# A change to a kernel

A Trainium2 kernel in raw Bass. Each change is traced through the code before it is run; then its result is given, and at the end why.

## The inputs

From the reference program:

~~~python
D_MODEL = 1024
BATCH = 1
SEQ = 256
DEPTH = 2
GRID_W = 64
CTX_LEN = 256
N_MIXERS = 4
N_MOD = 9
D_FF = 2816
NORM_EPS = 1e-6
POOL_WINDOWS = (2, 4, 8, 16)
POOL_GROUP = D_MODEL // len(POOL_WINDOWS)
CONV_WIDTH = 31
SHORT_CONV_WIDTH = 3
RET_HEADS = 8
RET_DK_HEAD = D_MODEL // RET_HEADS
RET_DV_HEAD = 2 * RET_DK_HEAD
RET_DK = RET_HEADS * RET_DK_HEAD
RET_DV = RET_HEADS * RET_DV_HEAD
RET_CHUNK = 128
ROPE_BASE = 10000.0
ROPE_SEQ_PAIRS = RET_DK_HEAD // 8
ROPE_GRID_PAIRS = (RET_DK_HEAD // 2 - ROPE_SEQ_PAIRS) // 2
LN2 = math.log(2.0)
N_POOL_LAYERS = (DEPTH + N_MIXERS - 1) // N_MIXERS
N_CONV_LAYERS = (DEPTH + N_MIXERS - 2) // N_MIXERS
N_RET_LAYERS = (DEPTH + N_MIXERS - 3) // N_MIXERS
N_SC_LAYERS = DEPTH // N_MIXERS
CTX_LAST_LAYER = DEPTH - 1 - (DEPTH - 3) % N_MIXERS
kernel_name = 'hybrid_interleaved_diffusion_backbone'
_drawn_inputs = setup_inputs
def setup_inputs(seed: int = 0) -> dict:
    key = jax.random.key(seed)
    ks = jax.random.split(key, 25)
    D = D_MODEL
    def nrm(k, shape, scale):
        return jax.random.normal(k, shape, jnp.float32) * scale
    base_log_eps = -(5.0 + jnp.arange(RET_HEADS, dtype=jnp.float32)) * LN2
    return {
        'x': nrm(ks[0], (BATCH, SEQ, D), 1.0),
        'c': nrm(ks[1], (BATCH, D), 1.0),
        'ctx': nrm(ks[2], (BATCH, CTX_LEN, D), 1.0),
        'c_ctx': nrm(ks[3], (D,), 1.0),
        'mod_w': nrm(ks[4], (DEPTH, D, N_MOD * D), 0.5 * D ** -0.5),
        'mod_b': nrm(ks[5], (DEPTH, N_MOD * D), 0.02),
        'norm_g': 1.0 + nrm(ks[6], (DEPTH, 3, D), 0.05),
        'final_g': 1.0 + nrm(ks[7], (D,), 0.05),
        'ffn_w_gate': nrm(ks[8], (DEPTH, 2, D, D_FF), D ** -0.5),
        'ffn_w_up': nrm(ks[9], (DEPTH, 2, D, D_FF), D ** -0.5),
        'ffn_w_down': nrm(ks[10], (DEPTH, 2, D_FF, D), D_FF ** -0.5),
        'pool_w': nrm(ks[11], (N_POOL_LAYERS, len(POOL_WINDOWS), POOL_GROUP, POOL_GROUP), POOL_GROUP ** -0.5),
        'pool_scale': 1.0 + nrm(ks[12], (N_POOL_LAYERS, D), 0.1),
        'conv_w_in': nrm(ks[13], (N_CONV_LAYERS, D, 2 * D), D ** -0.5),
        'conv_dw': nrm(ks[14], (N_CONV_LAYERS, CONV_WIDTH, D), CONV_WIDTH ** -0.5),
        'conv_ln_g': 1.0 + nrm(ks[15], (N_CONV_LAYERS, D), 0.05),
        'conv_ln_b': nrm(ks[16], (N_CONV_LAYERS, D), 0.02),
        'conv_w_out': nrm(ks[17], (N_CONV_LAYERS, D, D), D ** -0.5),
        'ret_w_in': nrm(ks[18], (N_RET_LAYERS, D, 2 * RET_DK + 2 * RET_DV), D ** -0.5),
        'ret_log_eps': base_log_eps[None, None, :] + nrm(ks[19], (N_RET_LAYERS, 2, RET_HEADS), 0.1),
        'ret_gn_g': 1.0 + nrm(ks[20], (N_RET_LAYERS, RET_DV), 0.05),
        'ret_w_out': nrm(ks[21], (N_RET_LAYERS, RET_DV, D), RET_DV ** -0.5),
        'sc_w_in': nrm(ks[22], (N_SC_LAYERS, D, 3 * D), D ** -0.5),
        'sc_conv': nrm(ks[23], (N_SC_LAYERS, SHORT_CONV_WIDTH, D), SHORT_CONV_WIDTH ** -0.5),
        'sc_w_out': nrm(ks[24], (N_SC_LAYERS, D, D), D ** -0.5),
    }
def setup_inputs(seed=0):
    import zlib
    import numpy as np
    out = dict(_drawn_inputs(seed))
    spreads = {}
    factors = {'conv_ln_g': 5.436, 'conv_ln_b': 8.0}
    for name, (base, spread) in spreads.items():
        noise = np.random.default_rng([zlib.crc32(name.encode()), seed]).standard_normal(out[name].shape)
        drawn = base * np.exp(spread * noise) if base else spread * noise
        out[name] = __import__('jax').numpy.asarray(drawn.astype(out[name].dtype))
    for name, factor in factors.items():
        out[name] = (out[name] * factor).astype(out[name].dtype)
    return out
~~~

## The kernel

This version passes the check below. Parts that the changes do not touch are left out, as marked.

~~~python
from contextlib import ExitStack
import concourse.bass as bass
from concourse import mybir
ALU = mybir.AluOpType
AX = mybir.AxisListType
ACT = mybir.ActivationFunctionType
F32 = mybir.dt.float32
F32R = mybir.dt.float32r
P = 128
EPS = 1e-6
POOL_WINDOWS = (2, 4, 8, 16)
PAD = 15
MOD_COLS = 512
BLK = 256
SUB = BLK // P
DIAG_SLOTS = 8
SQ = 32
CONV_TILES_ON_PE = (5, 6, 7)
def backbone_kernel(nc, x, c, mod_w, mod_b, norm_g, final_g, ffn_w_gate, ffn_w_up, ffn_w_down,
                    pool_w, pool_scale, conv_w_in, conv_dw, conv_ln_g, conv_ln_b, conv_w_out, out):
    _, L, D = x.shape
    DEPTH, _, _, FF = ffn_w_gate.shape
    TAPS = conv_dw.shape[1]
    KT = D // P
    NB = FF // BLK
    NC = D // BLK
    PAIRS = KT // 2
    N_MOD = mod_w.shape[2] // D
    MOD_UNITS = N_MOD * D // MOD_COLS
    MOD_SUB = MOD_COLS // P
    WIDTH = L + 2 * PAD
    LOOPS = (NB - 3) // 2
    assert DEPTH == 2 and L == 256 and KT == 8 and NB == 11 and NC == 4 and TAPS == 2 * PAD + 1
    assert MOD_UNITS == 18
    G0 = [0, NB + 1, 2 * NB + 1, 3 * NB + 1 + NC]
    U0 = [0, NB, 2 * NB, 3 * NB + NC]
    D0 = [0, NB, 2 * NB, 3 * NB + NC]
    GC, UC, DC = 3 * NB + 1, 3 * NB, 3 * NB
    MOD_PRE = 4
    MOD_AT = [5, 16, 26, None]
    MOD_LAST = [NB - 1, NB - 2, NB - 2, -1]
    MOD_GROUPS = [(0, 4), (4, 15), (15, 16), (16, 26), (26, 36)]
    D_LAST = D0[3] + NB - 2
    NORM_G, FINAL_G = 0, DEPTH * 3 * KT
    POOL_SC, LN_G, LN_B, C_COL = (FINAL_G + (j + 1) * KT for j in range(4))
    MOD_B = C_COL + KT
    DW = MOD_B + DEPTH * N_MOD * KT
    N_COLS = DW + TAPS * KT
    with ExitStack() as ctx:
        def sb(name, shape, dt=F32):
            return ctx.enter_context(nc.sbuf_tensor(name, shape, dt))
        def psum(name, shape):
            return ctx.enter_context(nc.psum_tensor(name, shape, F32))
        def sem(name):
            return ctx.enter_context(nc.semaphore(name))
        g_raw, u_raw = sb("g_raw", [P, 2, KT, BLK]), sb("u_raw", [P, 2, KT, BLK])
        d_raw = sb("d_raw", [P, 2, SUB, D])
        g_hi, g_lo = sb("g_hi", [P, 2, KT, BLK], F32R), sb("g_lo", [P, 2, KT, BLK], F32R)
# ... lines 59 to 62 left out
        wide = sb("wide", [P, KT, WIDTH])
        h_hi, h_lo = sb("h_hi", [P, KT, L], F32R), sb("h_lo", [P, KT, L], F32R)
        a_hi, a_lo = sb("a_hi", [P, 2, SUB, L], F32R), sb("a_lo", [P, 2, SUB, L], F32R)
        scr = sb("scr", [P, 2048])
        cols = sb("cols", [P, N_COLS])
        mcol = sb("mcol", [P, DEPTH * N_MOD * KT])
        acc = sb("acc", [P, MOD_COLS])
        turned = sb("turned", [P, MOD_COLS])
        part = sb("part", [P, DEPTH * MOD_UNITS, MOD_COLS // SQ])
        gather = sb("gather", [P, 2 * P - SQ])
        csilu = sb("csilu", [P, KT])
        coef = sb("coef", [P, KT])
        gcoef = sb("gcoef", [P, KT])
        edge = sb("edge", [P, len(POOL_WINDOWS), 2, max(POOL_WINDOWS) // 2])
        eps = sb("eps", [P, 1])
        mean_w = sb("mean_w", [P, P])
        ident = sb("ident", [P, P])
        x_rows = d_raw[:, 1]
        out_rows = d_raw[:, D_LAST % 2]
        conv = m_raw[:].rearrange("p a k n -> p (a k n)")[:, 0:KT * L].rearrange("p (k t) -> p k t", k=KT)
        vec_rows = scr[:, 0:5 * P].rearrange("p (r n) -> p r n", r=5)
        gated = scr[:, 0:512]
        prod = scr[:, 512:1024]
        sq = [scr[:, 512 * j:512 * (j + 1)] for j in range(2)]
        root, rstd = scr[:, 1024:1280], scr[:, 1280:1536]
        scaled = [scr[:, 1536 + 256 * j:1792 + 256 * j] for j in range(2)]
        run_sum = [scr[:, 544 * j:544 * (j + 1)].rearrange("p (k t) -> p k t", k=2) for j in range(2)]
        diag = scr[:, 1024:1024 + DIAG_SLOTS * P].rearrange("p (s n) -> p s n", s=DIAG_SLOTS)
        ps_g, ps_u, ps_mod, ps_stat = (psum(n, [P, 512]) for n in ("ps_g", "ps_u", "ps_mod", "ps_stat"))
        ps_d = psum("ps_d", [P, PAIRS, 512])
        CONV_BANK = dict(zip(CONV_TILES_ON_PE, (3, 2, 0)))
# ... lines 94 to 99 left out
        acc_step, turned_ready, part_ready = sem("acc_step"), sem("turned_ready"), sem("part_ready")
        reduced, mcol_ready = sem("reduced"), sem("mcol_ready")
        gated_ready, prod_ready, a_hi_ready, a_lo_ready = (
            sem("gated_ready"), sem("prod_ready"), sem("a_hi_ready"), sem("a_lo_ready"))
        bank_ready, x_ready, sq_ready, stat_step = sem("bank_ready"), sem("x_ready"), sem("sq_ready"), sem("stat_step")
        root_ready, rstd_ready, coef_ready = sem("root_ready"), sem("rstd_ready"), sem("coef_ready")
        scaled_ready, operand_ready, h_hi_ready, h_lo_ready = (
            sem("scaled_ready"), sem("operand_ready"), sem("h_hi_ready"), sem("h_lo_ready"))
        consts_ready, consts_step, xt_ready, cols_psum, cols_ready, csilu_ready = (
            sem("consts_ready"), sem("consts_step"), sem("xt_ready"), sem("cols_psum"),
            sem("cols_ready"), sem("csilu_ready"))
        edge_step, pool_in, pool_step = sem("edge_step"), sem("pool_in"), sem("pool_step")
        glu_gate_ready, glu_ready, tap_step, diag_ready, diag_used, conv_ready = (
            sem("glu_gate_ready"), sem("glu_ready"), sem("tap_step"), sem("diag_ready"), sem("diag_used"),
            sem("conv_ready"))
# ... lines 115 to 125 left out
        NORM_OF_STAGE = [0, 1, 2, 3, 4, 6, 7]
        LN_NORM = 5
        FFN_STAGE = [0, 2, 3, 5]
        FFN_LAYER = [0, 0, 1, 1]
        CONSTS = 3 + 2 * len(POOL_WINDOWS) + 1
        half_dw = TAPS * KT // 2
        dw_rows = conv_dw.rearrange("l w (k n) -> (l w k) n", n=P)
        vec_loads = [
# ... lines 134 to 142 left out
        VEC_LOADS = len(vec_loads)
        def mod_at(layer, k):
            return (layer * N_MOD + k) * KT
        def unit_at(v):
            first, last = MOD_AT[1], MOD_AT[1] + NB - 2
            return first if v == last else v + 1 if first <= v < last else v
        def f32(ap):
            return ap.bitcast(F32)
# ... lines 151 to 153 left out
            def load_g(n, i, src):
                if n >= 2:
                    sp.wait_ge(s_g_lo, n - 1 + 2 * i)
                else:
                    sp.wait_ge(acc_step, 4 * (3 + n))
                sp.dma_start(g_raw[:, n % 2], src).then_inc(g_in[n % 2], 16)
            def load_u(n, i, src):
                if n >= 2:
                    sp.wait_ge(s_u_lo, n - 1 + 2 * i)
                else:
                    sp.wait_ge(acc_step, 4 * (5 + n))
                sp.dma_start(u_raw[:, n % 2], src).then_inc(u_in[n % 2], 16)
            def load_d(n, i, src):
                if n >= 2:
                    sp.wait_ge(s_d_lo, n - 1 + 2 * i)
                elif n == 1:
                    sp.wait_ge(xt_ready, PAIRS)
                sp.dma_start(d_raw[:, n % 2], src).then_inc(d_in[n % 2], 16)
# ... lines 172 to 186 left out
            def ffn_g(f, b, i=0):
                load_g(G0[f] + b, i, gate_v[FFN_LAYER[f], f % 2, :, :, bass.ds(b * BLK + i * (2 * BLK), BLK)])
            def ffn_u(f, b, i=0):
                load_u(U0[f] + b, i, up_v[FFN_LAYER[f], f % 2, :, :, bass.ds(b * BLK + i * (2 * BLK), BLK)])
            def ffn_d(f, b, i=0):
                load_d(D0[f] + b, i, down_v[FFN_LAYER[f], f % 2, :, bass.ds(b * SUB + i * (2 * SUB), SUB), :])
            def conv_g(b):
                load_g(GC + b, 0, conv_in_v[0, :, :, b * BLK:(b + 1) * BLK])
            def conv_u(b):
                load_u(UC + b, 0, conv_in_v[0, :, :, D + b * BLK:D + (b + 1) * BLK])
            def conv_d(b):
                load_d(DC + b, 0, conv_out_v[0, :, b * SUB:(b + 1) * SUB, :])
            def steady(f, b, i=0):
                ffn_g(f, b + 2, i)
                ffn_u(f, b + 2, i)
                ffn_d(f, b + 1, i)
                if b <= MOD_LAST[f]:
                    load_mod(MOD_AT[f] + b, i)
            def middle(f):
                steady(f, 0)
                with sp.Fori(0, LOOPS) as i:
                    steady(f, 1, i)
                    steady(f, 2, i)
# ... lines 210 to 265 left out
        def _(pool):
            nc.gpsimd.memset(ident[:], 0.0).then_inc(consts_step, 1)
            pool.wait_ge(consts_step, 1)
            nc.gpsimd.affine_select(out=ident[:], in_=ident[:], compare_op=ALU.not_equal, fill=1.0, base=0,
                                    pattern=[[-1, P]], channel_multiplier=1).then_inc(consts_ready, 1)
            nc.gpsimd.memset(mean_w[:], 1.0 / D).then_inc(consts_ready, 1)
            nc.gpsimd.memset(gather[:], 0.0).then_inc(consts_step, 1)
            for b in range(P // SQ):
                pool.wait_ge(consts_step, 2 + b)
                nc.gpsimd.affine_select(out=gather[:, P - SQ:P], in_=gather[:, P - SQ:P], compare_op=ALU.not_equal,
                                        fill=1.0, base=-SQ * b, pattern=[[-1, SQ]],
                                        channel_multiplier=1).then_inc(consts_step, 1)
            nc.gpsimd.memset(eps[:], EPS).then_inc(consts_ready, 1)
            nc.gpsimd.memset(edge[:], 1.0).then_inc(consts_step, 1)
            pool.wait_ge(consts_step, 3 + P // SQ)
            for g, w in enumerate(POOL_WINDOWS):
                nc.gpsimd.iota(edge[:, g, 0, 0:w // 2], pattern=[[1, w // 2]], base=w // 2, channel_multiplier=0,
                               allow_small_or_imprecise_dtypes=True).then_inc(consts_ready, 1)
                nc.gpsimd.iota(edge[:, g, 1, 0:w // 2], pattern=[[-1, w // 2]], base=w, channel_multiplier=0,
                               allow_small_or_imprecise_dtypes=True).then_inc(consts_ready, 1)
            nc.gpsimd.memset(wide[:], 0.0).then_inc(consts_ready, 1)
        @block.scalar
        def _(act):
            def hi_g(n, i=0):
                act.wait_ge(g_in[n % 2], 16 * (n // 2 + 2) + 16 * i)
                if n >= 2:
                    act.wait_ge(gu_done, n - 1 + 2 * i)
                nc.scalar.activation(g_hi[:, n % 2], g_raw[:, n % 2], ACT.Copy).then_inc(s_g_hi, 1)
            def hi_u(n, i=0):
                act.wait_ge(u_in[n % 2], 16 * (n // 2 + 2) + 16 * i)
                if n >= 2:
                    act.wait_ge(gu_done, (n - 1 if n - 2 < NB else n) + 2 * i)
                nc.scalar.activation(u_hi[:, n % 2], u_raw[:, n % 2], ACT.Copy).then_inc(s_u_hi, 1)
            def hi_d(n, i=0):
                act.wait_ge(d_in[n % 2], 16 * (n // 2 + 1 + n % 2) + 16 * i)
                if n >= 2:
                    act.wait_ge(d_done, n - 1 + 2 * i)
                nc.scalar.activation(d_hi[:, n % 2], d_raw[:, n % 2], ACT.Copy).then_inc(s_d_hi, 1)
            def block_gate(f, b, i=0):
                e = NB * f + b
                act.wait_ge(gu_done, G0[f] + b + 1 + 2 * i)
                if e >= 1:
                    act.wait_ge(prod_ready, e + 2 * i)
                nc.scalar.activation(gated, ps_g[:], ACT.Silu).then_inc(gated_ready, 1)
            def block_hi(f, b, i=0):
                act.wait_ge(prod_ready, NB * f + b + 1 + 2 * i)
                if b >= 2:
                    act.wait_ge(d_done, D0[f] + b - 1 + 2 * i)
                nc.scalar.activation(a_hi[:, b % 2].rearrange("p j t -> p (j t)"), prod, ACT.Copy).then_inc(a_hi_ready, 1)
            def steady(f, b, i=0):
                block_gate(f, b, i)
                if b == 0:
                    block_hi(f, b, i)
                hi_g(G0[f] + b + 2, i)
                if b > 0:
                    block_hi(f, b, i)
                hi_u(U0[f] + b + 2, i)
                hi_d(D0[f] + b + 1, i)
            def middle(f):
                steady(f, 0)
                with act.Fori(0, LOOPS) as i:
                    steady(f, 1, i)
                    steady(f, 2, i)
            def norm_root(r, source, source_ready):
                nc.scalar.preload_act_table(ACT.Sqrt)
                for q in range(PAIRS):
                    act.wait_ge(*source_ready(q))
                    if q >= 2:
                        act.wait_ge(stat_step, PAIRS * r + q - 1)
                    nc.scalar.activation(sq[q % 2], source[:, 2 * q:2 * q + 2].rearrange("p k t -> p (k t)"),
                                         ACT.Square).then_inc(sq_ready, 1)
                act.wait_ge(stat_step, PAIRS * (r + 1))
                nc.scalar.activation(root, ps_stat[:, 0:L], ACT.Sqrt, bias=eps[:]).then_inc(root_ready, 1)
                nc.scalar.preload_act_table(ACT.Silu)
            def norm_tiles(r, shift):
                for k in range(KT):
                    act.wait_ge(scaled_ready, KT * r + k + 1)
                    ins = nc.scalar.activation(wide[:, k, PAD:PAD + L], scaled[k % 2], ACT.Identity,
                                               scale=coef[:, k:k + 1], bias=shift[:, k:k + 1])
                    if r == 1:
                        ins.then_inc(pool_in, 1)
                        continue
                    ins.then_inc(operand_ready, 1)
                    nc.scalar.activation(h_hi[:, k], scaled[k % 2], ACT.Identity,
                                         scale=coef[:, k:k + 1], bias=shift[:, k:k + 1]).then_inc(h_hi_ready, 1)
            def stage(s, layer, k):
                r = NORM_OF_STAGE[s]
                norm_root(r, xs, lambda q: (x_ready, PAIRS * s + q + 1))
                m = mod_at(layer, 3 * k)
                norm_tiles(r, mcol[:, m:m + KT])
            for dst, src in vec_loads[VEC_LOADS // 2:]:
                act.dma_start(dst, src).then_inc(vec_in, 16)
            nc.scalar.preload_act_table(ACT.Silu)
            act.wait_ge(cols_ready, 1)
# ... lines 360 to 374 left out
            block_hi(0, NB - 1)
            hi_g(NB + 1)
            stage(1, 0, 1)
            for k in range(KT):
                act.wait_ge(operand_ready, KT + k + 1)
                nc.scalar.activation(h_hi[:, k], wide[:, k, PAD:PAD + L], ACT.Copy).then_inc(h_hi_ready, 1)
            hi_u(NB + 1)
            hi_d(NB)
            norm_root(2, xs, lambda q: (x_ready, PAIRS * 2 + q + 1))
# ... lines 384 to 396 left out
            def diag_tap(upto):
                while n[0] < upto:
                    if n[0] >= DIAG_SLOTS:
                        act.wait_ge(diag_used, n[0] - DIAG_SLOTS + 1)
                    col = DW + n[0] % TAPS * KT + CONV_TILES_ON_PE[n[0] // TAPS]
                    nc.scalar.activation(diag[:, n[0] % DIAG_SLOTS], ident[:], ACT.Copy,
                                         scale=cols[:, col:col + 1]).then_inc(diag_ready, 1)
                    n[0] += 1
# ... lines 405 to 452 left out
        def _(dve):
            def lo_g(n, i=0):
                dve.wait_ge(s_g_hi, n + 1 + 2 * i)
                dve.tensor_tensor(g_lo[:, n % 2], g_raw[:, n % 2], f32(g_hi[:, n % 2]), ALU.subtract).then_inc(s_g_lo, 1)
            def lo_u(n, i=0):
                dve.wait_ge(s_u_hi, n + 1 + 2 * i)
                dve.tensor_tensor(u_lo[:, n % 2], u_raw[:, n % 2], f32(u_hi[:, n % 2]), ALU.subtract).then_inc(s_u_lo, 1)
            def lo_d(n, i=0):
                dve.wait_ge(s_d_hi, n + 1 + 2 * i)
                dve.tensor_tensor(d_lo[:, n % 2], d_raw[:, n % 2], f32(d_hi[:, n % 2]), ALU.subtract).then_inc(s_d_lo, 1)
# ... lines 463 to 477 left out
            def mod_turn(v, i=0):
                dve.wait_ge(acc_step, 8 * v + 8 + 16 * i)
                if v >= 1:
                    dve.wait_ge(part_ready, v + 2 * i)
                dve.transpose(turned[:], acc[:]).then_inc(turned_ready, 1)
            def mod_sum(v, i=0):
                dve.wait_ge(turned_ready, v + 1 + 2 * i)
                dve.tensor_reduce(part[:, bass.ds(unit_at(v) + 2 * i, 1)], turned[:].rearrange("p (m q) -> p m q", q=SQ),
                                  AX.X, ALU.add).then_inc(part_ready, 1)
            def mod_unit(v):
                for k in range(KT):
                    mod_step(v, k)
                mod_turn(v)
                mod_sum(v)
            def mod_out(group):
                first, end = MOD_GROUPS[group]
                dve.wait_ge(reduced, group + 1)
                dve.tensor_tensor(mcol[:, first * MOD_SUB:end * MOD_SUB], ps_mod[:, 0:(end - first) * MOD_SUB],
                                  cols[:, MOD_B + first * MOD_SUB:MOD_B + end * MOD_SUB], ALU.add).then_inc(mcol_ready, 1)
            def block_out(f, b, i=0):
                e = NB * f + b
                dve.wait_ge(gated_ready, e + 1 + 2 * i)
                if e >= 1:
                    dve.wait_ge(a_lo_ready, e + 2 * i)
                dve.tensor_tensor(prod, gated, ps_u[:], ALU.mult).then_inc(prod_ready, 1)
                dve.wait_ge(a_hi_ready, e + 1 + 2 * i)
                dve.tensor_tensor(a_lo[:, b % 2].rearrange("p j t -> p (j t)"), prod,
                                  f32(a_hi[:, b % 2].rearrange("p j t -> p (j t)")), ALU.subtract).then_inc(a_lo_ready, 1)
            def steady(f, b, i=0):
                block_out(f, b, i)
                if (f, b) == (0, 0):
                    mod_unit(MOD_PRE)
                last = MOD_AT[f] + b - 1 if MOD_AT[f] and 1 <= b <= MOD_LAST[f] + 1 else None
                this = MOD_AT[f] + b if b <= MOD_LAST[f] else None
                if last is not None:
                    mod_turn(last, i)
                lo_g(G0[f] + b + 2, i)
                if last is not None:
                    mod_sum(last, i)
                if this is not None:
                    mod_step(this, 0, i)
                lo_u(U0[f] + b + 2, i)
                if this is not None:
                    mod_step(this, 1, i)
                lo_d(D0[f] + b + 1, i)
                if this is not None:
                    for k in range(2, KT):
                        mod_step(this, k, i)
            def middle(f):
                steady(f, 0)
                with dve.Fori(0, LOOPS) as i:
                    steady(f, 1, i)
                    steady(f, 2, i)
            def norm_coef(s, layer, k):
                g = NORM_G + (layer * 3 + k) * KT
                m = mod_at(layer, 3 * k + 1)
                dve.scalar_tensor_tensor(out=coef[:], in0=mcol[:, m:m + KT], scalar=1.0, in1=cols[:, g:g + KT],
                                         op0=ALU.add, op1=ALU.mult).then_inc(coef_ready, 1)
            def residual(s, wait, gate):
                for q in range(PAIRS):
                    dve.wait_ge(*wait(q))
                    for k in (2 * q, 2 * q + 1):
                        ins = dve.scalar_tensor_tensor(out=xs[:, k], in0=ps_d[:, q, (k % 2) * L:(k % 2 + 1) * L],
                                                       scalar=gate[:, k:k + 1], in1=xs[:, k], op0=ALU.mult, op1=ALU.add)
                    ins.then_inc(x_ready, 1)
            def norm_rstd(r):
                dve.wait_ge(root_ready, r + 1)
                dve.reciprocal(rstd, root).then_inc(rstd_ready, 1)
                dve.wait_ge(rstd_ready, r + 1)
            def scale_tile(r, k, source):
                if k >= 2:
                    if r == 1:
                        dve.wait_ge(pool_in, k - 1)
                    elif r == NORM_OF_STAGE[6]:
                        dve.wait_ge(operand_ready, KT * r + k - 1)
                    elif r == LN_NORM:
                        dve.wait_ge(operand_ready, KT * r + k - 1)
                    else:
                        dve.wait_ge(h_hi_ready, KT * r + k - 1)
                dve.tensor_tensor(scaled[k % 2], source[:, k], rstd, ALU.mult).then_inc(scaled_ready, 1)
            def norm_tiles(r):
                for k in range(KT):
                    scale_tile(r, k, xs)
                    if k >= 1 and r != 1:
                        norm_lo(r, k - 1)
                if r != 1:
                    norm_lo(r, KT - 1)
            def norm_lo(r, k):
                dve.wait_ge(h_hi_ready, KT * r + k + 1)
                dve.tensor_tensor(h_lo[:, k], wide[:, k, PAD:PAD + L], f32(h_hi[:, k]), ALU.subtract).then_inc(h_lo_ready, 1)
            def stage_norm(s):
                norm_rstd(NORM_OF_STAGE[s])
                norm_tiles(NORM_OF_STAGE[s])
            def half_gate(layer, k):
                m = mod_at(layer, 3 * k + 2)
                dve.tensor_scalar(gcoef[:], mcol[:, m:m + KT], 0.5, None, ALU.mult).then_inc(coef_ready, 1)
            def ffn_bank(f):
                k = [0, 2, 3, 5][f]
                return lambda q: (bank_ready, 3 * k + q + 1) if q < PAIRS - 1 else (d_done, D0[f] + NB)
            dve.wait_ge(cols_psum, 1)
            dve.tensor_copy(cols[:], ps_u[:, 0:N_COLS]).then_inc(cols_ready, 1)
            dve.wait_ge(csilu_ready, 1)
            mod_unit(0)
            mod_unit(1)
            mod_unit(2)
# ... lines 583 to 597 left out
            mod_turn(MOD_AT[0] + NB - 2)
            mod_sum(MOD_AT[0] + NB - 2)
            mod_unit(MOD_AT[0] + NB - 1)
            dve.wait_ge(consts_ready, CONSTS)
            dve.reciprocal(edge[:], edge[:]).then_inc(edge_step, 1)
            dve.wait_ge(edge_step, 1)
            for g, w in enumerate(POOL_WINDOWS):
                dve.tensor_scalar(edge[:, g], edge[:, g], float(w), None, ALU.mult).then_inc(edge_step, 1)
            mod_out(1)
            dve.wait_ge(mcol_ready, 2)
            norm_coef(1, 0, 1)
            half_gate(0, 0)
            dve.wait_ge(coef_ready, 3)
            residual(1, ffn_bank(0), gcoef)
            stage_norm(1)
            mod_out(2)
            dve.wait_ge(edge_step, 1 + len(POOL_WINDOWS))
            steps = 0
            for g, w in enumerate(POOL_WINDOWS):
                dve.wait_ge(pool_in, 2 * g + 2)
                if g >= 1:
                    dve.wait_ge(operand_ready, KT + 2 * g)
                ks = slice(2 * g, 2 * g + 2)
                first = PAD - w // 2
                n = L + w - 2
                cur = wide[:, ks, first:first + n + 1]
                half = 1
                turn = 0
                while half < w:
                    n = L + w - 2 * half
                    dst = run_sum[turn][:, :, 0:n]
                    dve.tensor_tensor(dst, cur[:, :, 0:n], cur[:, :, half:half + n], ALU.add).then_inc(pool_step, 1)
                    steps += 1
                    dve.wait_ge(pool_step, steps)
                    cur, half, turn = run_sum[turn], 2 * half, 1 - turn
                for e, at in enumerate((0, L - w // 2)):
                    piece = cur[:, :, at:at + w // 2]
                    dve.tensor_tensor(piece, piece, edge[:, g, e, 0:w // 2].unsqueeze(1).to_broadcast([P, 2, w // 2]),
                                      ALU.mult).then_inc(pool_step, 1)
                    steps += 1
                dve.wait_ge(pool_step, steps)
                for k in (0, 1):
                    own = wide[:, 2 * g + k, PAD:PAD + L]
                    dve.scalar_tensor_tensor(out=own, in0=cur[:, k, 0:L], scalar=1.0 / w, in1=own,
                                             op0=ALU.mult, op1=ALU.subtract).then_inc(operand_ready, 1)
                if g >= 1:
                    norm_lo(1, 2 * g - 2)
                    norm_lo(1, 2 * g - 1)
            norm_lo(1, KT - 2)
            norm_lo(1, KT - 1)
            m = mod_at(0, 5)
            dve.tensor_tensor(gcoef[:], mcol[:, m:m + KT], cols[:, POOL_SC:POOL_SC + KT], ALU.mult).then_inc(coef_ready, 1)
            dve.wait_ge(mcol_ready, 3)
            norm_coef(2, 0, 2)
# ... lines 652 to 678 left out
            def glu(b):
                dve.wait_ge(glu_gate_ready, b + 1)
                src = ps_g if b % 2 == 0 else ps_d[:, 0]
                for k in (0, 1):
                    dve.tensor_tensor(wide[:, 2 * b + k, PAD:PAD + L], gated[:, k * L:(k + 1) * L],
                                      src[:, k * L:(k + 1) * L], ALU.mult).then_inc(glu_ready, 1)
# ... lines 685 to 753 left out
        def _(pe):
            def mm3(dst, w_hi, w_lo, m_hi, m_lo, start, stop):
                pe.matmul(dst, w_hi, m_hi, start=start, stop=False, skip_group_check=True)
                pe.matmul(dst, w_hi, m_lo, start=False, stop=False, skip_group_check=True)
                return pe.matmul(dst, w_lo, m_hi, start=False, stop=stop, skip_group_check=True)
# ... lines 759 to 778 left out
            def ffn_block(f, b, i=0):
                e = NB * f + b
                if e >= 1:
                    pe.wait_ge(prod_ready, e + 2 * i)
                gate_up(G0[f] + b, U0[f] + b, KT * NORM_OF_STAGE[FFN_STAGE[f]] if b == 0 else None, i)
            def mod_reduce(group):
                first, end = MOD_GROUPS[group]
                pe.wait_ge(part_ready, end)
                if group >= 1:
                    pe.wait_ge(mcol_ready, group)
                for m in range(P // SQ):
                    sums = part[:, first:end].rearrange("p v (j m) -> p m (v j)", m=P // SQ)[:, m]
                    mm = pe.matmul(ps_mod[:, 0:(end - first) * MOD_SUB], gather[:, P - SQ - SQ * m:2 * P - SQ - SQ * m],
                                   sums, start=(m == 0), stop=(m == P // SQ - 1), skip_group_check=True)
                mm.then_inc(reduced, 1)
            def down_unit(d, first, m_hi, m_lo, tiles, i=0, stop=False):
                for j in range(SUB):
                    for k in tiles:
                        mm = mm3(ps_d[:, k // 2, (k % 2) * L:(k % 2 + 1) * L], d_hi[:, d % 2, j, k * P:(k + 1) * P],
                                 d_lo[:, d % 2, j, k * P:(k + 1) * P], m_hi(j), m_lo(j),
                                 start=(first and j == 0 and k % 2 == 0), stop=(stop and j == SUB - 1))
                return mm
            def last_down(d, m_hi, m_lo):
                for q in range(PAIRS):
                    mm = down_unit(d, False, m_hi, m_lo, (2 * q, 2 * q + 1), stop=True)
                    mm.then_inc(bank_ready if q < PAIRS - 1 else d_done, 1)
            def ffn_down(f, b, i=0):
                d = D0[f] + b
                pe.wait_ge(s_d_lo, d + 1 + 2 * i)
                pe.wait_ge(a_lo_ready, NB * f + b + 1 + 2 * i)
                m_hi, m_lo = (lambda j: a_hi[:, b % 2, j]), (lambda j: a_lo[:, b % 2, j])
                if b == NB - 1:
                    last_down(d, m_hi, m_lo)
                else:
                    down_unit(d, b == 0, m_hi, m_lo, range(KT), i).then_inc(d_done, 1)
            def steady(f, b, i=0):
                ffn_block(f, b, i)
                ffn_down(f, b - 1, i)
            def ffn(f):
                ffn_block(f, 0)
                steady(f, 1)
                with pe.Fori(0, LOOPS) as i:
                    steady(f, 2, i)
                    steady(f, 3, i)
                steady(f, NB - 1)
                if f < 3:
                    mod_reduce((1, 3, 4)[f])
                ffn_down(f, NB - 1)
            def stat(r):
                for q in range(PAIRS):
                    pe.wait_ge(sq_ready, PAIRS * r + q + 1)
                    for k in (0, 1):
                        mm = pe.matmul(ps_stat[:, 0:L], mean_w[:], sq[q % 2][:, k * L:(k + 1) * L],
                                       start=(q == 0 and k == 0), stop=(q == PAIRS - 1 and k == 1), skip_group_check=True)
                    mm.then_inc(stat_step, 1)
            pe.wait_ge(consts_ready, CONSTS)
            pe.wait_ge(vec_in, 16 * VEC_LOADS)
# ... lines 836 to 841 left out
            for q in range(PAIRS):
                for k in (0, 1):
                    for a in range(L // P):
                        mm = pe.transpose(ps_d[:, q, k * L + a * P:k * L + (a + 1) * P],
                                          x_rows[:, a, (2 * q + k) * P:(2 * q + k + 1) * P], ident[:])
                mm.then_inc(xt_ready, 1)
            stat(0)
            mod_reduce(0)
            ffn(0)
            stat(1)
            mod_reduce(2)
            pe.wait_ge(s_g_lo, NB + 1)
            slot = NB % 2
            for g in range(len(POOL_WINDOWS)):
                pe.wait_ge(h_lo_ready, KT * 1 + 2 * g + 2)
                for m in range(SUB):
                    for j in range(SUB):
                        mm = mm3(ps_d[:, g, m * L:(m + 1) * L], g_hi[:, slot, 2 * g + j, m * P:(m + 1) * P],
                                 g_lo[:, slot, 2 * g + j, m * P:(m + 1) * P], h_hi[:, 2 * g + j], h_lo[:, 2 * g + j],
                                 start=(m == 0 and j == 0), stop=(j == SUB - 1))
                mm.then_inc(bank_ready if g < PAIRS - 1 else gu_done, 1)
            stat(2)
            for f in (1, 2):
                ffn(f)
                stat(NORM_OF_STAGE[f + 2])
# ... lines 867 to 906 left out
_INS = ['x', 'c', 'mod_w', 'mod_b', 'norm_g', 'final_g', 'ffn_w_gate', 'ffn_w_up', 'ffn_w_down', 'pool_w',
        'pool_scale', 'conv_w_in', 'conv_dw', 'conv_ln_g', 'conv_ln_b', 'conv_w_out']
def kernel(**inputs):
    import numpy as _np
    import concourse.bacc as _bacc
    from concourse import mybir as _mybir
    from concourse.bass_utils import run_bass_kernel_spmd as _run
    nc = _bacc.Bacc("TRN2", target_bir_lowering=False, num_devices=1,
                    dynamic_dma_scratch_size=1024)
    arrays, args = {}, []
    for name in _INS:
        a = _np.ascontiguousarray(inputs[name])
        arrays[f"in_{name}_dram"] = a
        args.append(nc.dram_tensor(f"in_{name}_dram", a.shape, _mybir.dt.from_np(a.dtype), kind="ExternalInput").ap())
    x = inputs['x']
    out = nc.dram_tensor("out_0_dram", x.shape, _mybir.dt.from_np(_np.dtype(x.dtype)), kind="ExternalOutput").ap()
# ... lines 923 to 926 left out
~~~

## The check

Each version is built for the chip and then run in the instruction-level simulator with its race detector on. The run must end, and the outputs must be finite and agree with the reference within bounds. A version can fail by a data race, a semaphore race, a deadlock, NaN or inf, wrong values, a read of memory that it has not written, or a refusal by the build. The simulator fills memory that was never written with NaN and refuses most reads of bytes that still belong to an earlier tile.

## Change 1, to the kernel above

~~~diff
--- before.py
+++ after.py
@@ -29,6 +29,7 @@
     MOD_UNITS = N_MOD * D // MOD_COLS
     MOD_SUB = MOD_COLS // P
     WIDTH = L + 2 * PAD
+    REACH = P + max(POOL_WINDOWS) // 2
     LOOPS = (NB - 3) // 2
     assert DEPTH == 2 and L == 256 and KT == 8 and NB == 11 and NC == 4 and TAPS == 2 * PAD + 1
     assert MOD_UNITS == 18
@@ -69,12 +70,12 @@
         acc = sb("acc", [P, MOD_COLS])
         turned = sb("turned", [P, MOD_COLS])
         part = sb("part", [P, DEPTH * MOD_UNITS, MOD_COLS // SQ])
-        gather = sb("gather", [P, 2 * P - SQ])
         csilu = sb("csilu", [P, KT])
         coef = sb("coef", [P, KT])
         gcoef = sb("gcoef", [P, KT])
         edge = sb("edge", [P, len(POOL_WINDOWS), 2, max(POOL_WINDOWS) // 2])
         eps = sb("eps", [P, 1])
+        pool_mat = sb("pool_mat", [P, len(POOL_WINDOWS), L // P, REACH])
         mean_w = sb("mean_w", [P, P])
         ident = sb("ident", [P, P])
         x_rows = d_raw[:, 1]
@@ -84,9 +85,10 @@
         gated = scr[:, 0:512]
         prod = scr[:, 512:1024]
         sq = [scr[:, 512 * j:512 * (j + 1)] for j in range(2)]
-        root, rstd = scr[:, 1024:1280], scr[:, 1280:1536]
+        gather = scr[:, 1024:1024 + 2 * P - SQ]
+        rstd = scr[:, 1280:1536]
         scaled = [scr[:, 1536 + 256 * j:1792 + 256 * j] for j in range(2)]
-        run_sum = [scr[:, 544 * j:544 * (j + 1)].rearrange("p (k t) -> p k t", k=2) for j in range(2)]
+        pool_rows = [acc, turned]
         diag = scr[:, 1024:1024 + DIAG_SLOTS * P].rearrange("p (s n) -> p s n", s=DIAG_SLOTS)
         ps_g, ps_u, ps_mod, ps_stat = (psum(n, [P, 512]) for n in ("ps_g", "ps_u", "ps_mod", "ps_stat"))
         ps_d = psum("ps_d", [P, PAIRS, 512])
@@ -108,7 +110,8 @@
         consts_ready, consts_step, xt_ready, cols_psum, cols_ready, csilu_ready = (
             sem("consts_ready"), sem("consts_step"), sem("xt_ready"), sem("cols_psum"),
             sem("cols_ready"), sem("csilu_ready"))
-        edge_step, pool_in, pool_step = sem("edge_step"), sem("pool_in"), sem("pool_step")
+        edge_ready, share_ready, rows_psum, rows_ready = (
+            sem("edge_ready"), sem("share_ready"), sem("rows_psum"), sem("rows_ready"))
         glu_gate_ready, glu_ready, tap_step, diag_ready, diag_used, conv_ready = (
             sem("glu_gate_ready"), sem("glu_ready"), sem("tap_step"), sem("diag_ready"), sem("diag_used"),
             sem("conv_ready"))
@@ -127,7 +130,8 @@
         LN_NORM = 5
         FFN_STAGE = [0, 2, 3, 5]
         FFN_LAYER = [0, 0, 1, 1]
-        CONSTS = 3 + 2 * len(POOL_WINDOWS) + 1
+        CONSTS = 4
+        POOL_CONSTS = CONSTS + len(POOL_WINDOWS) * (L // P)
         half_dw = TAPS * KT // 2
         dw_rows = conv_dw.rearrange("l w (k n) -> (l w k) n", n=P)
         vec_loads = [
@@ -269,21 +273,45 @@
             nc.gpsimd.affine_select(out=ident[:], in_=ident[:], compare_op=ALU.not_equal, fill=1.0, base=0,
                                     pattern=[[-1, P]], channel_multiplier=1).then_inc(consts_ready, 1)
             nc.gpsimd.memset(mean_w[:], 1.0 / D).then_inc(consts_ready, 1)
-            nc.gpsimd.memset(gather[:], 0.0).then_inc(consts_step, 1)
+            nc.gpsimd.memset(gather, 0.0).then_inc(consts_step, 1)
             for b in range(P // SQ):
                 pool.wait_ge(consts_step, 2 + b)
                 nc.gpsimd.affine_select(out=gather[:, P - SQ:P], in_=gather[:, P - SQ:P], compare_op=ALU.not_equal,
                                         fill=1.0, base=-SQ * b, pattern=[[-1, SQ]],
                                         channel_multiplier=1).then_inc(consts_step, 1)
             nc.gpsimd.memset(eps[:], EPS).then_inc(consts_ready, 1)
+            nc.gpsimd.memset(wide[:], 0.0).then_inc(consts_ready, 1)
             nc.gpsimd.memset(edge[:], 1.0).then_inc(consts_step, 1)
             pool.wait_ge(consts_step, 3 + P // SQ)
             for g, w in enumerate(POOL_WINDOWS):
                 nc.gpsimd.iota(edge[:, g, 0, 0:w // 2], pattern=[[1, w // 2]], base=w // 2, channel_multiplier=0,
-                               allow_small_or_imprecise_dtypes=True).then_inc(consts_ready, 1)
+                               allow_small_or_imprecise_dtypes=True).then_inc(edge_ready, 1)
                 nc.gpsimd.iota(edge[:, g, 1, 0:w // 2], pattern=[[-1, w // 2]], base=w, channel_multiplier=0,
-                               allow_small_or_imprecise_dtypes=True).then_inc(consts_ready, 1)
-            nc.gpsimd.memset(wide[:], 0.0).then_inc(consts_ready, 1)
+                               allow_small_or_imprecise_dtypes=True).then_inc(edge_ready, 1)
+            pool.wait_ge(share_ready, 1)
+            step = 3 + P // SQ
+            for g, w in enumerate(POOL_WINDOWS):
+                mat = pool_mat[:, g]
+                nc.gpsimd.memset(mat, 1.0 / w).then_inc(consts_step, 1)
+                step += 1
+                pool.wait_ge(consts_step, step)
+                for a, at in enumerate((0, REACH - w // 2)):
+                    nc.gpsimd.tensor_copy(mat[:, a, at:at + w // 2], edge[:, g, a, 0:w // 2]).then_inc(consts_step, 1)
+                    step += 1
+                pool.wait_ge(consts_step, step)
+                for a in range(L // P):
+                    nc.gpsimd.affine_select(out=mat[:, a], in_=mat[:, a], compare_op=ALU.is_ge, fill=0.0,
+                                            base=(P + REACH - L) * a + w // 2, pattern=[[-1, REACH]], channel_multiplier=1).then_inc(consts_step, 1)
+                step += L // P
+                pool.wait_ge(consts_step, step)
+                for a in range(L // P):
+                    nc.gpsimd.affine_select(out=mat[:, a], in_=mat[:, a], compare_op=ALU.is_ge, fill=0.0,
+                                            base=w // 2 - 1 - (P + REACH - L) * a, pattern=[[1, REACH]], channel_multiplier=-1).then_inc(consts_step, 1)
+                step += L // P
+                pool.wait_ge(consts_step, step)
+                for a in range(L // P):
+                    own = mat[:, a, (P + REACH - L) * a:(P + REACH - L) * a + P]
+                    nc.gpsimd.tensor_tensor(own, own, ident[:], ALU.subtract).then_inc(consts_ready, 1)
         @block.scalar
         def _(act):
             def hi_g(n, i=0):
@@ -335,17 +363,13 @@
                     nc.scalar.activation(sq[q % 2], source[:, 2 * q:2 * q + 2].rearrange("p k t -> p (k t)"),
                                          ACT.Square).then_inc(sq_ready, 1)
                 act.wait_ge(stat_step, PAIRS * (r + 1))
-                nc.scalar.activation(root, ps_stat[:, 0:L], ACT.Sqrt, bias=eps[:]).then_inc(root_ready, 1)
+                nc.scalar.activation(rstd, ps_stat[:, 0:L], ACT.Sqrt, bias=eps[:]).then_inc(root_ready, 1)
                 nc.scalar.preload_act_table(ACT.Silu)
             def norm_tiles(r, shift):
                 for k in range(KT):
                     act.wait_ge(scaled_ready, KT * r + k + 1)
-                    ins = nc.scalar.activation(wide[:, k, PAD:PAD + L], scaled[k % 2], ACT.Identity,
-                                               scale=coef[:, k:k + 1], bias=shift[:, k:k + 1])
-                    if r == 1:
-                        ins.then_inc(pool_in, 1)
-                        continue
-                    ins.then_inc(operand_ready, 1)
+                    nc.scalar.activation(wide[:, k, PAD:PAD + L], scaled[k % 2], ACT.Identity,
+                                         scale=coef[:, k:k + 1], bias=shift[:, k:k + 1]).then_inc(operand_ready, 1)
                     nc.scalar.activation(h_hi[:, k], scaled[k % 2], ACT.Identity,
                                          scale=coef[:, k:k + 1], bias=shift[:, k:k + 1]).then_inc(h_hi_ready, 1)
             def stage(s, layer, k):
@@ -375,9 +399,6 @@
             block_hi(0, NB - 1)
             hi_g(NB + 1)
             stage(1, 0, 1)
-            for k in range(KT):
-                act.wait_ge(operand_ready, KT + k + 1)
-                nc.scalar.activation(h_hi[:, k], wide[:, k, PAD:PAD + L], ACT.Copy).then_inc(h_hi_ready, 1)
             hi_u(NB + 1)
             hi_d(NB)
             norm_root(2, xs, lambda q: (x_ready, PAIRS * 2 + q + 1))
@@ -542,26 +563,32 @@
                     ins.then_inc(x_ready, 1)
             def norm_rstd(r):
                 dve.wait_ge(root_ready, r + 1)
-                dve.reciprocal(rstd, root).then_inc(rstd_ready, 1)
+                dve.reciprocal(rstd, rstd).then_inc(rstd_ready, 1)
                 dve.wait_ge(rstd_ready, r + 1)
             def scale_tile(r, k, source):
                 if k >= 2:
-                    if r == 1:
-                        dve.wait_ge(pool_in, k - 1)
-                    elif r == NORM_OF_STAGE[6]:
-                        dve.wait_ge(operand_ready, KT * r + k - 1)
-                    elif r == LN_NORM:
+                    if r in (NORM_OF_STAGE[6], LN_NORM):
                         dve.wait_ge(operand_ready, KT * r + k - 1)
                     else:
                         dve.wait_ge(h_hi_ready, KT * r + k - 1)
                 dve.tensor_tensor(scaled[k % 2], source[:, k], rstd, ALU.mult).then_inc(scaled_ready, 1)
+            def pool_copy(g):
+                dve.wait_ge(rows_psum, g + 1)
+                if g == 0:
+                    dve.wait_ge(turned_ready, MOD_GROUPS[2][1])
+                elif g == 1:
+                    dve.wait_ge(part_ready, MOD_GROUPS[2][1])
+                else:
+                    dve.wait_ge(bank_ready, 3 + g - 1)
+                dve.tensor_copy(pool_rows[g % 2][:], (ps_g, ps_u)[g % 2][:]).then_inc(rows_ready, 1)
             def norm_tiles(r):
                 for k in range(KT):
                     scale_tile(r, k, xs)
-                    if k >= 1 and r != 1:
+                    if k >= 1:
                         norm_lo(r, k - 1)
-                if r != 1:
-                    norm_lo(r, KT - 1)
+                    if r == 1 and k in (4, 6):
+                        pool_copy(k // 2 - 2)
+                norm_lo(r, KT - 1)
             def norm_lo(r, k):
                 dve.wait_ge(h_hi_ready, KT * r + k + 1)
                 dve.tensor_tensor(h_lo[:, k], wide[:, k, PAD:PAD + L], f32(h_hi[:, k]), ALU.subtract).then_inc(h_lo_ready, 1)
@@ -576,6 +603,8 @@
                 return lambda q: (bank_ready, 3 * k + q + 1) if q < PAIRS - 1 else (d_done, D0[f] + NB)
             dve.wait_ge(cols_psum, 1)
             dve.tensor_copy(cols[:], ps_u[:, 0:N_COLS]).then_inc(cols_ready, 1)
+            dve.wait_ge(edge_ready, 2 * len(POOL_WINDOWS))
+            dve.reciprocal(edge[:], edge[:]).then_inc(share_ready, 1)
             dve.wait_ge(csilu_ready, 1)
             mod_unit(0)
             mod_unit(1)
@@ -598,11 +627,6 @@
             mod_turn(MOD_AT[0] + NB - 2)
             mod_sum(MOD_AT[0] + NB - 2)
             mod_unit(MOD_AT[0] + NB - 1)
-            dve.wait_ge(consts_ready, CONSTS)
-            dve.reciprocal(edge[:], edge[:]).then_inc(edge_step, 1)
-            dve.wait_ge(edge_step, 1)
-            for g, w in enumerate(POOL_WINDOWS):
-                dve.tensor_scalar(edge[:, g], edge[:, g], float(w), None, ALU.mult).then_inc(edge_step, 1)
             mod_out(1)
             dve.wait_ge(mcol_ready, 2)
             norm_coef(1, 0, 1)
@@ -611,40 +635,8 @@
             residual(1, ffn_bank(0), gcoef)
             stage_norm(1)
             mod_out(2)
-            dve.wait_ge(edge_step, 1 + len(POOL_WINDOWS))
-            steps = 0
-            for g, w in enumerate(POOL_WINDOWS):
-                dve.wait_ge(pool_in, 2 * g + 2)
-                if g >= 1:
-                    dve.wait_ge(operand_ready, KT + 2 * g)
-                ks = slice(2 * g, 2 * g + 2)
-                first = PAD - w // 2
-                n = L + w - 2
-                cur = wide[:, ks, first:first + n + 1]
-                half = 1
-                turn = 0
-                while half < w:
-                    n = L + w - 2 * half
-                    dst = run_sum[turn][:, :, 0:n]
-                    dve.tensor_tensor(dst, cur[:, :, 0:n], cur[:, :, half:half + n], ALU.add).then_inc(pool_step, 1)
-                    steps += 1
-                    dve.wait_ge(pool_step, steps)
-                    cur, half, turn = run_sum[turn], 2 * half, 1 - turn
-                for e, at in enumerate((0, L - w // 2)):
-                    piece = cur[:, :, at:at + w // 2]
-                    dve.tensor_tensor(piece, piece, edge[:, g, e, 0:w // 2].unsqueeze(1).to_broadcast([P, 2, w // 2]),
-                                      ALU.mult).then_inc(pool_step, 1)
-                    steps += 1
-                dve.wait_ge(pool_step, steps)
-                for k in (0, 1):
-                    own = wide[:, 2 * g + k, PAD:PAD + L]
-                    dve.scalar_tensor_tensor(out=own, in0=cur[:, k, 0:L], scalar=1.0 / w, in1=own,
-                                             op0=ALU.mult, op1=ALU.subtract).then_inc(operand_ready, 1)
-                if g >= 1:
-                    norm_lo(1, 2 * g - 2)
-                    norm_lo(1, 2 * g - 1)
-            norm_lo(1, KT - 2)
-            norm_lo(1, KT - 1)
+            pool_copy(2)
+            pool_copy(3)
             m = mod_at(0, 5)
             dve.tensor_tensor(gcoef[:], mcol[:, m:m + KT], cols[:, POOL_SC:POOL_SC + KT], ALU.mult).then_inc(coef_ready, 1)
             dve.wait_ge(mcol_ready, 3)
@@ -798,17 +790,19 @@
                                  d_lo[:, d % 2, j, k * P:(k + 1) * P], m_hi(j), m_lo(j),
                                  start=(first and j == 0 and k % 2 == 0), stop=(stop and j == SUB - 1))
                 return mm
-            def last_down(d, m_hi, m_lo):
+            def last_down(d, m_hi, m_lo, group=None):
                 for q in range(PAIRS):
                     mm = down_unit(d, False, m_hi, m_lo, (2 * q, 2 * q + 1), stop=True)
                     mm.then_inc(bank_ready if q < PAIRS - 1 else d_done, 1)
+                    if q == 0 and group is not None:
+                        mod_reduce(group)
             def ffn_down(f, b, i=0):
                 d = D0[f] + b
                 pe.wait_ge(s_d_lo, d + 1 + 2 * i)
                 pe.wait_ge(a_lo_ready, NB * f + b + 1 + 2 * i)
                 m_hi, m_lo = (lambda j: a_hi[:, b % 2, j]), (lambda j: a_lo[:, b % 2, j])
                 if b == NB - 1:
-                    last_down(d, m_hi, m_lo)
+                    last_down(d, m_hi, m_lo, {1: 3, 2: 4}.get(f))
                 else:
                     down_unit(d, b == 0, m_hi, m_lo, range(KT), i).then_inc(d_done, 1)
             def steady(f, b, i=0):
@@ -821,8 +815,8 @@
                     steady(f, 2, i)
                     steady(f, 3, i)
                 steady(f, NB - 1)
-                if f < 3:
-                    mod_reduce((1, 3, 4)[f])
+                if f == 0:
+                    mod_reduce(1)
                 ffn_down(f, NB - 1)
             def stat(r):
                 for q in range(PAIRS):
@@ -852,14 +846,34 @@
             mod_reduce(2)
             pe.wait_ge(s_g_lo, NB + 1)
             slot = NB % 2
-            for g in range(len(POOL_WINDOWS)):
+            pe.wait_ge(prod_ready, NB)
+            pe.wait_ge(consts_ready, POOL_CONSTS)
+            def pool_product(g):
                 pe.wait_ge(h_lo_ready, KT * 1 + 2 * g + 2)
+                if g >= 2:
+                    pe.wait_ge(rows_ready, g - 1)
+                for a in range(L // P):
+                    for j in range(SUB):
+                        at = slice(P * a, P * (a + 1))
+                        mm = mm3((ps_g, ps_u)[g % 2][:, a * BLK:(a + 1) * BLK], h_hi[:, 2 * g + j, at], h_lo[:, 2 * g + j, at],
+                                 g_hi[:, slot, 2 * g + j], g_lo[:, slot, 2 * g + j], start=(a == 0 and j == 0), stop=(j == SUB - 1))
+                mm.then_inc(rows_psum, 1)
+            def pool_tokens(g):
+                pe.wait_ge(rows_ready, g + 1)
                 for m in range(SUB):
-                    for j in range(SUB):
-                        mm = mm3(ps_d[:, g, m * L:(m + 1) * L], g_hi[:, slot, 2 * g + j, m * P:(m + 1) * P],
-                                 g_lo[:, slot, 2 * g + j, m * P:(m + 1) * P], h_hi[:, 2 * g + j], h_lo[:, 2 * g + j],
-                                 start=(m == 0 and j == 0), stop=(j == SUB - 1))
+                    for a in range(L // P):
+                        reach = slice(m * L + (L - REACH) * a, m * L + (L - REACH) * a + REACH)
+                        mm = pe.matmul(ps_d[:, g, reach], pool_rows[g % 2][:, a * BLK + m * P:a * BLK + (m + 1) * P],
+                                       pool_mat[:, g, a], start=(m == 0 and a == 0), stop=(a == L // P - 1), skip_group_check=True)
                 mm.then_inc(bank_ready if g < PAIRS - 1 else gu_done, 1)
+            pool_product(0)
+            pool_product(1)
+            pool_tokens(0)
+            pool_product(2)
+            pool_tokens(1)
+            pool_product(3)
+            pool_tokens(2)
+            pool_tokens(3)
             stat(2)
             for f in (1, 2):
                 ffn(f)
@@ -912,7 +926,7 @@
     from concourse import mybir as _mybir
     from concourse.bass_utils import run_bass_kernel_spmd as _run
     nc = _bacc.Bacc("TRN2", target_bir_lowering=False, num_devices=1,
-                    dynamic_dma_scratch_size=1024)
+                    dynamic_dma_scratch_size=512)
     arrays, args = {}, []
     for name in _INS:
         a = _np.ascontiguousarray(inputs[name])
~~~

### Trace

1. Hunks in order.
 - `REACH` = 128 + 8 = 136.
 - SBUF: `gather` loses its own tensor and becomes `scr[:, 1024:1248]`; `pool_mat` [P, 4, 2, 136] is added; `root` goes, and Sqrt and reciprocal share `rstd` (1280:1536); `run_sum` goes; `pool_rows` aliases `acc` and `turned`.
 - Semaphores: `edge_step`, `pool_in`, `pool_step` out; `edge_ready`, `share_ready`, `rows_psum`, `rows_ready` in. `CONSTS` = 4, `POOL_CONSTS` = 12.
 - Pool queue: `wide` memset moved up, band matrices built.
 - ACT: norm 1 now writes `wide` and `h_hi` like the others; the copy loop is gone.
 - DVE: in-place reciprocal, `pool_copy`, edge reciprocal early, running sums removed.
 - PE: `mod_reduce(3)` and `(4)` moved inside `last_down`; `pool_product`/`pool_tokens` use `ps_g`, `ps_u`, `ps_d`.
 - Host: DMA scratch 1024 to 512.

2. Space in bytes per partition. `g_raw`, `u_raw`, `d_raw` 49152; `g_hi`/`g_lo` 32768. Lines 59 to 62 are left out; by use they hold `u_hi`/`u_lo` 32768, `d_hi`/`d_lo` 32768, `xs` 8192 and `m_raw`, inferred as 16384 (two slots of four k rows of 512). Running total 172032. `wide` 9152, h pair 16384, a pair 8192, `scr` 8192: 213952. `cols` 480 columns = 1920, `mcol` 576, `acc` and `turned` 4096, `part` 2304, three small ones 96, `edge` 256, `eps` 4 (32 if padded), `mean_w` and `ident` 1024: about 224256. `pool_mat` 4352 gives about 228608, or 228636 padded. The Trainium skill (SBUF) gives 224 KiB = 229376 active; less 512 scratch is 228864. It fits by some 230 bytes, and with 1024 scratch it would not, which explains the last hunk. Every printed DMA is issued by `sp` or `act`, so the software ring is not seen in use. The inferred tensors keep this from being exact.

3. Is `gather` complete before `mod_reduce(0)`? `CONSTS` = 4 counts ident, mean_w, eps, wide, all before `pool.wait_ge(consts_step, 3 + P // SQ)`. `mod_reduce(0)` also waits `part_ready` 4. DVE reaches its first `mod_unit` only after `edge_ready` 8, and those iotas follow `consts_step` 7 = 1 ident + 1 gather memset + 4 selects + 1 edge memset. Closed through DVE.

4. Who else writes columns 1024..1247 of `scr` while `gather` lives? `vec_rows` ends at 640, `sq`/`prod` at 1024, `rstd` starts at 1280, `scaled` at 1536. The old `run_sum[1]` (544..1088) and `root` would have hit it, and both are gone. `diag` covers it, but belongs to the conv stage. The last gather read is `mod_reduce(4)` in ffn 2's `last_down`, before the later `bank_ready` and `d_done` on PE; matmuls complete in order. `norm_root` of the conv stage waits for x_ready behind that `d_done`. The diag_tap calls are left out; slots 4 to 7 overlap `scaled`, so the stage's norm has to precede diag filling in general.

5. `rstd` in place: could Sqrt of norm r+1 overwrite it while `scale_tile` reads? ACT waited `scaled_ready` for all eight tiles of norm r first. The reciprocal reads after `root_ready`, and tiles read after `rstd_ready`. For the LN norm, Sqrt now lands on diag slots 2 and 3; it waits `stat_step`, from PE statistics on the conv results. No hole.

6. Pool queue counts. `share_ready` needs DVE's edge reciprocal, which needs `cols_psum` and `edge_ready`; PE gets to `cols_psum` on `consts_ready` 4 and `vec_in`. No cycle. Each g adds 1 memset, 2 copies, 2 selects, 2 selects to `consts_step`: 7 to 14, 21, 28, 35, each waited in full. `consts_ready` ends at 4 + 8 = 12 = `POOL_CONSTS`.

7. Matrix values. P + REACH − L = 8. Chunk 0: t = col, s = p; the first select keeps w/2 + s − t ≥ 0, the second w/2 − 1 + t − s ≥ 0, so s runs t − w/2 .. t + w/2 − 1, the old window. Chunk 1: t = 120 + col, s = 128 + p, s − t = 8 + p − col, which matches both bases. For w = 16, chunk 0 reaches t = 135 and chunk 1 starts at t = 121: inside 0..135 and 120..255. The reciprocal edges 1/(w/2 + j) sit in columns 0.. and 1/(w − j) in columns 136 − w/2.., tokens 256 − w/2... The identity is subtracted at columns 0..127 and 8..135, where t = s. The old result was W applied to (pooled − own); applying W first is the same linear map.

8. `pool_product(g)`: stationary h [channels, 128 tokens], moving weights [channels, 256], output [128, 256] at a*256; the bank fills 0..511. One start on the first matmul. The a = 1 columns then find cleared bits and overwrite, the rule in the Trainium skill's PSUM page. `pool_tokens`: start only at m = 0, a = 0. Columns 0..135 overwrite; 120..255 add on 120..135 and overwrite 136..255; 256..391 overwrite; 376..511 add on 376..391. All 512 columns come out right. Operands are fp32 in SBUF, and output stays in one bank.

9. Handshake run. PE waits `prod_ready` 11, which covers both last readers of `ps_g` and `ps_u`. DVE: scale 4, lo 3 gives `h_lo_ready` 12, so products 0 and 1 can run; `pool_copy(0)` waits `rows_psum` 1 and `turned_ready` 16. tokens(0) takes `rows_ready` 1. At k = 6, lo 5 gives 14, then `pool_copy(1)` with `part_ready` 16. product(2) waits `rows_ready` 1 and 14: met. tokens(1) raises `bank_ready` to 5. product(3) waits `rows_ready` 2 and 16: met after the norm. copies 2 and 3 wait `bank_ready` 4 and 5, meaning tokens(0) and tokens(1) have read `acc` and `turned`. tokens(3) gives `gu_done`. `mod_reduce(2)` ahead of these needs `part_ready` 16 and `mcol_ready` 2, both earlier on DVE.

10. New cycle risk: `pool_copy(0)` depends on PE's `s_g_lo` 12, that is `lo_g(11)`. Lines 598 to 651 hold no `lo_g`, so it sits before or after. The printed start, `mod_turn(14)` and `mod_sum(14)`, is block 10's tail, and `steady`'s pattern puts `lo_g(b + 2)` = 11 in block 9, in the left-out lines 583 to 597. ACT likewise has `hi_g(NB + 1)` after block 10. The pattern says no cycle, but the line itself is unseen.

11. Removed waits. The running sums held DVE until ACT had finished with `coef`; now `norm_lo(1, 7)` waits `h_hi_ready` 16 before `norm_coef(2)`. `operand_ready` and `h_hi_ready` still rise 8 in norm 1. `scaled[k % 2]` reuse waits `h_hi_ready` 8 + k − 1, past both ACT reads. `acc` is next written in ffn 1's `steady`, after `block_out` waits on PE's new block, hence after tokens(3). ffn 1's writes to `ps_g`/`ps_u` follow tokens(3), which waited `rows_ready` 4. tokens(0) into `ps_d` follows `residual(1)` through `rows_ready`.

12. Moved `mod_reduce(3)`/`(4)`: `part_ready` 26 and 36 were needed earlier before, so the later point adds no cycle. Target `ps_mod` is a bank apart from `ps_d`, with `mcol_ready` guarding its reuse. The default `group=None` serves other callers.

13. Weighing: no fault follows from the printed lines. The riskiest new access is the reuse of `acc`/`turned` as `pool_rows` in copies 2 and 3, closed by `dve.wait_ge(bank_ready, 3 + g - 1)`. Remaining doubt lies in the tight space sum and the unseen place of `lo_g(11)`. The forecast is that the version passes.

Verdict before the run: it passes the check (chance of passing: 87 in 100).

### Result

The version passed the check.

## Why change 1 passed

A near version failed with a data race:

~~~text
RaceCondition: Single-core race (core 0)
WRITE(edge) without proper synchronization with prior op WRITE(edge) which is Pool instruction #16, but this WRITE is only synchronized with Pool instructions through #13.
Prior Instruction I-562 :  PL Memset out=[dt.float32@edge_set:[[64, 128], [1, 64]]] mode=Const constant=1065353216  update:S[consts_step]++1
Current Instruction I-564 :  PL Iota wait:S[consts_step]>=6 out=[dt.float32@edge_set:[[64, 128], [1, 1]]] pattern=[[1, 1]] base=1 channel_multiplier=0  update:S[edge_ready]++1
~~~

From that version to this one:

~~~diff
--- before.py
+++ after.py
@@ -283,5 +283,5 @@
             nc.gpsimd.memset(wide[:], 0.0).then_inc(consts_ready, 1)
             nc.gpsimd.memset(edge[:], 1.0).then_inc(consts_step, 1)
-            pool.wait_ge(consts_step, 2 + P // SQ)
+            pool.wait_ge(consts_step, 3 + P // SQ)
             for g, w in enumerate(POOL_WINDOWS):
                 nc.gpsimd.iota(edge[:, g, 0, 0:w // 2], pattern=[[1, w // 2]], base=w // 2, channel_multiplier=0,
@@ -290,5 +290,5 @@
                                allow_small_or_imprecise_dtypes=True).then_inc(edge_ready, 1)
             pool.wait_ge(share_ready, 1)
-            step = 2 + P // SQ
+            step = 3 + P // SQ
             for g, w in enumerate(POOL_WINDOWS):
                 mat = pool_mat[:, g]
~~~

The easiest place to break is the counting on `consts_step`, where gpsimd rewrites its own data. The increments before the iotas are one for the `ident` memset, one for the `gather` memset, four for the `affine_select` calls and one for `edge`: 7. `pool.wait_ge(consts_step, 3 + P // SQ)` waits for exactly 7. That line already stood in the kernel before the change.

The near version waits for `2 + P // SQ` = 6, which the fourth select already meets. The message names the pair: Memset I-562 writes `edge` and updates `consts_step`, and Iota I-564 waits only for 6. The rule behind the message: a Pool write over an earlier Pool write needs a wait that covers it or an explicit drain.

The added `step = 3 + P // SQ` carries the same base on. Each window adds 7, so the totals are 14, 21, 28 and 35, and each later rewrite of `mat` waits for all earlier ones. With base 6 each of those waits would likely be one short (not run separately).

Memset and Iota both start at partition 0. The Trainium skill describes stale data only where a different core wrote, so harm on a chip is not shown for I-562 and I-564.

The trace in hindsight. The forecast was right. Step 3 counts the seven increments behind the iota wait, and step 6 counts seven per window to 35. The trace used the 7 to order `gather` and never asked whether the `edge` memset precedes the iotas, the pair the near version breaks; step 13 named `acc`/`turned` instead.

Step 2 is false in "228608, or 228636 padded" and "some 230 bytes". Its parts sum to 228580, or 228608 with `eps` padded, which leaves at most 284 or 256 bytes under 228864.

Step 2 rested on inferred `m_raw` and other left-out tensors, step 10 on the unseen `lo_g(11)`, and steps 4 and 5 on unseen diag and conv code. The pass settles that the build found space and that the simulator met no deadlock or race there.

To carry over. When set-up work on gpsimd is reordered or extended, recount every increment of the step semaphore up to each wait, and check that the wait covers the last write to the bytes rewritten next, on the same queue too.
